# A change to a kernel

A Trainium2 kernel in raw Bass for eight cores. Each change is traced through the code before it is run; then its result is given, and at the end why.

## The inputs

From the reference program:

~~~python
D_MODEL = 1024
BATCH = 4
SEQ = 4096
DEPTH = 1
N_META = 16
CONV_WIDTH = D_MODEL
CONV_KERNEL = 31
POOL_WIDTH = D_MODEL
POOL_WINDOWS = (2, 4, 8, 16)
N_POOL_GROUPS = len(POOL_WINDOWS)
POOL_GROUP_DIM = POOL_WIDTH // N_POOL_GROUPS
N_BRANCHES = 2
D_FF = int(math.ceil(8 * D_MODEL / 3 / 256) * 256)
D_IN = 2 * CONV_WIDTH + POOL_WIDTH + N_BRANCHES * D_MODEL
RMS_EPS = 1e-6
LN_EPS = 1e-5
kernel_name = "hybrid_conv_pool_gated_encoder_block"
def setup_inputs(seed: int = 0) -> dict:
    key = jax.random.key(seed)
    ks = jax.random.split(key, 24)
    f32 = jnp.float32
    L, D = DEPTH, D_MODEL
    def nrm(k, shape, fan_in):
        return jax.random.normal(k, shape, f32) * (fan_in ** -0.5)
    def gain(k, shape):
        return 1.0 + 0.05 * jax.random.normal(k, shape, f32)
    return {
        "x": jax.random.normal(ks[0], (BATCH, SEQ, D), f32),
        "meta_tokens": jax.random.normal(ks[1], (N_META, D), f32),
        "g_mix": gain(ks[2], (L, D)),
        "w_in": nrm(ks[3], (L, D, D_IN), D),
        "b_gate": 0.02 * jax.random.normal(ks[4], (L, N_BRANCHES * D), f32),
        "w_dw": nrm(ks[5], (L, CONV_KERNEL, CONV_WIDTH), CONV_KERNEL),
        "b_dw": 0.02 * jax.random.normal(ks[6], (L, CONV_WIDTH), f32),
        "ln_g": gain(ks[7], (L, CONV_WIDTH)),
        "ln_b": 0.02 * jax.random.normal(ks[8], (L, CONV_WIDTH), f32),
        "w_conv_out": nrm(ks[9], (L, CONV_WIDTH, D), CONV_WIDTH),
        "w_pool": nrm(ks[10], (L, N_POOL_GROUPS, POOL_GROUP_DIM, POOL_GROUP_DIM), POOL_GROUP_DIM),
        "pool_scale": gain(ks[11], (L, POOL_WIDTH)),
        "w_pool_out": nrm(ks[12], (L, POOL_WIDTH, D), POOL_WIDTH),
        "w_o": nrm(ks[13], (L, D, D), D),
        "g_ffn": gain(ks[14], (L, D)),
        "w_ffn_gate": nrm(ks[15], (L, D, D_FF), D),
        "w_ffn_up": nrm(ks[16], (L, D, D_FF), D),
        "w_ffn_down": nrm(ks[17], (L, D_FF, D), D_FF),
        "g_final": gain(ks[18], (D,)),
    }
~~~

## The kernel

This version passes the check below.

~~~python
import numpy as np
import ml_dtypes
import concourse.bass as bass
import concourse.mybir as mybir
from concourse.bass_utils import run_bass_kernel_spmd
F32 = mybir.dt.float32
BF16 = mybir.dt.bfloat16
ALU = mybir.AluOpType
AF = mybir.ActivationFunctionType
D = 1024
KC = 8
SEQ = 4096
BATCH = 4
NMETA = 16
DFF = 2816
NFC = DFF // 128
NCORES = 8
TOK = 2048
TT = 1024
NT = TOK // TT
NB = TT // 512
HALO = 15
EXT = TT + 2 * HALO + 1
REPW = EXT - 3
EXTP = 1056
XROWS = TOK + 2 * HALO + 2
WINS = (2, 4, 8, 16)
RMS_EPS = 1e-6
LN_EPS = 1e-5
GRAN = 64
PSUM_G0 = 10_000_000
RING = 21
UNIT = 1024
PC_BGA, PC_BGB, PC_BDW, PC_LNG, PC_LNB, PC_PSC = 0, 8, 16, 24, 32, 40
PC_COLS = 48
P1_STEPS = ["v0", "v1", "p6", "v2", "p7", "c0", "v3", "c1", "w3", "p4", "v4", "c2", "p5", "v5", "c3", "w2",
            "p2", "v6", "c4", "v7", "c5", "p3", "w1", "p0", "c6", "w0", "p1", "c7"]
P2_STEPS = ["G0", "G1", "P0", "P1", "G2", "P2", "G3", "Y0.0", "Y1.0", "Y2.0", "Y0.1", "Y1.1", "Y2.1", "P3", "Y3.0", "Y3.1"]
for _c in range(4, KC):
    P2_STEPS += [f"G{_c}", f"P{_c}", f"Y{_c}.0", f"Y{_c}.1"]
START = """L3 I4 A0 B0 T0 I4 L4 A1 E0d W1 B1 T1 I4 L5 A2 E1d W1 B2 T2 A3 E2d B3 G00 T3 L6 A4 E3a W1 B4 H00 T4 L7 A5 E4d W1 B5
V00 G10 T5 C0 A6 E5a W1 B6 H10 G01 T6 A7 E6d W1 B7 V10 H01 T7 A8 E7a V01 B8 G11 H11 T8 W2 E8d G02 H02 V11 V02 R0
G12 H12 V12 S0""".split()
def unit_order():
    names = []
    for st in P1_STEPS:
        c = st[1:]
        if st[0] == "v":
            names += [f"val{c}", f"gate{c}"]
        elif st[0] == "p":
            names.append(f"pool{c}")
        elif st[0] == "c":
            names.append(f"cl{c}")
        elif st[0] == "w":
            names += [f"pr{2 * int(c)}", f"pr{2 * int(c) + 1}"]
    for st in P2_STEPS:
        c = st[1:].split(".")[0]
        if st[0] == "G":
            names += [f"gA{c}", f"gB{c}"]
        elif st[0] == "Y" and f"co{c}" not in names:
            names.append(f"co{c}")
    names += [f"wo{k}" for k in range(KC)]
    for f in range(NFC):
        names += [f"fg{f}", f"fu{f}"]
    names += [f"fd{h}_{t}" for h in range(2) for t in range(NFC // 2)]
    return names
UNITS = unit_order()
NU = len(UNITS)
class Prod:
    def __init__(self, sem, inc):
        self.sem = sem
        self.inc = inc
        self.count = 0
class Rec(Prod):
    def __init__(self, name, sem, is_pe=False):
        super().__init__(sem, 1)
        self.name = name
        self.is_pe = is_pe
        self.ops = []
        self.waited = {}
class Sched:
    def __init__(self, nc):
        self.nc = nc
        self.bases = {}
        self.lw = {}
        self.rd = {}
        self.gcache = {}
    def gran(self, ap):
        name = ap.tensor.name
        if name not in self.bases:
            return ()
        key = (name, ap.offset, tuple(ap.ap), str(ap.dtype))
        g = self.gcache.get(key)
        if g is not None:
            return g
        base = self.bases[name]
        esz = mybir.dt.size(ap.dtype)
        dims = [(int(s), int(c)) for (s, c) in list(ap.ap)[1:]]
        if not dims:
            dims = [(1, 1)]
        ls, lc = dims[-1]
        outer = dims[:-1]
        span = ((lc - 1) * abs(ls) + 1) * esz if ls != 0 else esz
        pitch, parts = int(ap.ap[0][0]), int(ap.ap[0][1])
        p0, free = (int(ap.offset) // pitch, int(ap.offset) % pitch) if pitch > 0 else (0, int(ap.offset))
        groups = range(p0 // 32, (p0 + parts - 1) // 32 + 1)
        offs = [free * esz]
        for (s, c) in outer:
            if s == 0 or c == 1:
                continue
            offs = [o + i * s * esz for o in offs for i in range(c)]
        gs = set()
        for o in offs:
            lo = (base + o)
            hi = lo + span
            gs.update(4 * t + q for t in range(lo // GRAN, (hi - 1) // GRAN + 1) for q in groups)
        g = frozenset(gs)
        self.gcache[key] = g
        return g
    def _deps(self, rg, wg, prod, val):
        deps = {}
        def upd(p, v):
            if deps.get(p, 0) < v:
                deps[p] = v
        lw, rd = self.lw, self.rd
        for g in rg:
            w = lw.get(g)
            if w is not None:
                upd(*w)
        for g in wg:
            w = lw.get(g)
            if w is not None:
                upd(*w)
            r = rd.get(g)
            if r:
                for p, v in r.items():
                    upd(p, v)
        for g in rg:
            r = rd.get(g)
            if r is None:
                rd[g] = {prod: val}
            else:
                r[prod] = val
        for g in wg:
            lw[g] = (prod, val)
            rd[g] = None
        return deps
    def _waits(self, rec, deps):
        for p, v in deps.items():
            if p is rec:
                if rec.is_pe:
                    continue
                assert v <= rec.count, "self-dependency on unsignaled op"
            if rec.waited.get(p, 0) >= v:
                continue
            rec.waited[p] = v
            rec.ops.append(("wait", p.sem, v))
    def _sets(self, reads, writes, xr, xw):
        rg = set(xr)
        for a in reads:
            rg.update(self.gran(a))
        wg = set(xw)
        for a in writes:
            wg.update(self.gran(a))
        return rg, wg
    def op(self, rec, fn, reads, writes, signal=True, xr=(), xw=()):
        rg, wg = self._sets(reads, writes, xr, xw)
        deps = self._deps(rg, wg, rec, rec.count + 1)
        self._waits(rec, deps)
        rec.ops.append(("ins", fn, signal))
        if signal:
            rec.count += 1
    def dma(self, rec, dsem, out_ap, in_ap, xr=(), xw=(), val=None):
        rg, wg = self._sets([in_ap], [out_ap], xr, xw)
        if val is None:
            val = dsem.count + 16
        deps = self._deps(rg, wg, dsem, val)
        self._waits(rec, deps)
        rec.ops.append(("dma", out_ap, in_ap, dsem.sem))
        dsem.count += 16
    def wait_prod(self, rec, prod):
        if prod.count > 0 and rec.waited.get(prod, 0) < prod.count:
            rec.waited[prod] = prod.count
            rec.ops.append(("wait", prod.sem, prod.count))
def replay(e, rec):
    for o in rec.ops:
        if o[0] == "wait":
            e.wait_ge(o[1], o[2])
        elif o[0] == "ins":
            r = o[1](e)
            if o[2]:
                r.then_inc(rec.sem, 1)
        else:
            e.dma_start(out=o[1], in_=o[2]).then_inc(o[3], 16)
def build_nc():
    nc = bass.Bass("TRN2", target_bir_lowering=False)
    S = Sched(nc)
    xe = nc.dram_tensor("xe", [XROWS, D], F32, kind="ExternalInput")
    wst = nc.dram_tensor("wst", [NU, 128, UNIT], F32, kind="ExternalInput")
    wp_d = nc.dram_tensor("wpt", [4, 128, 512], F32, kind="ExternalInput")
    pc_d = nc.dram_tensor("pc", [128, PC_COLS], F32, kind="ExternalInput")
    gb_d = nc.dram_tensor("gb", [128, 3 * D], F32, kind="ExternalInput")
    id_d = nc.dram_tensor("ident", [128, 128], BF16, kind="ExternalInput")
    ic_d = nc.dram_tensor("invc", [128, 32], F32, kind="ExternalInput")
    out_d = nc.dram_tensor("out", [TOK, D], F32, kind="ExternalOutput")
    base0 = (nc.sbuf_base + 63) // 64 * 64
    top = nc.sbuf_top
    def alloc_at(name, shape, dt, off):
        t = nc.alloc_sbuf_tensor_at(name, list(shape), dt, offset=off)
        S.bases[t.name] = off
        return t
    class Area:
        def __init__(self, start, end):
            self.cur = start
            self.end = end
        def get(self, name, shape, dt):
            size = int(np.prod(shape[1:])) * mybir.dt.size(dt)
            off = self.cur
            self.cur += (size + 63) // 64 * 64
            assert self.cur <= self.end, (name, self.cur, self.end)
            return alloc_at(name, shape, dt, off)
    fix = Area(base0, top)
    ring = [fix.get(f"wr{i}", [128, UNIT], BF16) for i in range(RING)]
    wpf = fix.get("wpf", [128, KC, D], BF16)
    uT = fix.get("uT", [128, KC, EXTP], BF16)
    gb = fix.get("gb_s", [128, 3, D], F32)
    pc = fix.get("pc_s", [128, PC_COLS], F32)
    ident = fix.get("ident_s", [128, 128], BF16)
    ones = fix.get("ones_s", [128, 128], F32)
    nhalf = fix.get("nhalf_s", [128, 16], F32)
    hsum = fix.get("hsum", [128, 8, 16], F32)
    lnst = fix.get("lnst", [128, 32], F32)
    invc = fix.get("invc_s", [128, 32], F32)
    NST = 12
    stats = fix.get("stats", [128, NST, 16], F32)
    tmp8 = fix.get("tmp8", [128, 16], F32)
    R0 = fix.cur
    NUB = 4
    ff = Area(R0, top)
    h1 = [ff.get(f"h1_{s}", [128, D], F32) for s in range(8)]
    vT = ff.get("vT", [128, KC, TT], BF16)
    f_start = ff.cur
    fT = ff.get("fT", [128, NFC, TT], BF16)
    f_end = ff.cur
    sgf = [ff.get(f"sgf{i}", [128, 512], F32) for i in range(2)]
    s_end = ff.cur
    xt = [ff.get(f"xt{i}", [128, D], F32) for i in range(3)]
    ub_start = ff.cur
    ub = [ff.get(f"ub{i}", [128, D], BF16) for i in range(NUB)]
    sqj = ff.get("sqj", [128, D], BF16)
    m0 = Area(R0, f_start)
    d_sb = m0.get("d_sb", [128, KC, NB, 512], F32)
    m2T = m0.get("m2T", [128, KC, TT], BF16)
    actT = alloc_at("actT", [128, KC, NB, 1024], BF16, R0)
    m1 = Area(f_start, f_end)
    aT = [m1.get(f"aT{i}", [128, EXTP], BF16) for i in range(3)]
    m1d = Area(ub_start, ub_start + NUB * 2048 + 2048)
    rep = [(m1 if i < 2 else m1d).get(f"rep{i}", [128, 4, EXTP], BF16) for i in range(3)]
    wpt = [m1.get(f"wpt{i}", [128, 512], F32) for i in range(2)]
    wps = [m1.get(f"wps{i}", [128, 512], BF16) for i in range(4)]
    s1 = m1.get("s1", [128, EXTP], F32)
    s2 = m1.get("s2", [128, EXTP], F32)
    psb = m1.get("psb", [128, EXTP], F32)
    m1b = Area(f_end, s_end)
    sg = [m1b.get(f"sg{i}", [128, 512], F32) for i in range(2)]
    m1c = Area(s_end, s_end + 12288)
    acc_s = m1c.get("acc_s", [128, NB, 512], F32)
    acc_q = m1c.get("acc_q", [128, NB, 512], F32)
    sq = [m1c.get(f"sq{i}", [128, 512], F32) for i in range(2)]
    m2 = Area(f_start, s_end)
    mergedT = m2.get("mergedT", [128, KC, TT], BF16)
    m2b = Area(ub_start, ub_start + NUB * 2048)
    sgA = [(m2 if i < 6 else m2b).get(f"sgA{i}", [128, 512], F32) for i in range(8)]
    sgB = [(m2 if i < 6 else m2b).get(f"sgB{i}", [128, 512], F32) for i in range(8)]
    tn = [m2.get(f"tn{i}", [128, 512], F32) for i in range(4)]
    psum = []
    for i in range(8):
        t = nc.alloc_psum_tensor(f"ps{i}", [128, 512], F32)
        S.bases[t.name] = PSUM_G0 * GRAN + i * 2048
        psum.append(t)
    psum_bf = [p.bitcast(BF16) for p in psum]
    bank = [0]
    def nb():
        b = bank[0]
        bank[0] = (b + 1) % 8
        return b
    def sem(name):
        return nc.alloc_semaphore(name)
    PE = Rec("pe", sem("s_pe"), is_pe=True)
    ACT = Rec("act", sem("s_act"))
    DVE = Rec("dve", sem("s_dve"))
    POOL = Rec("pool", sem("s_pool"))
    SP = Rec("sp", sem("s_sp"))
    gb_sem = [Prod(sem(f"d_gb{i}"), 16) for i in range(3)]
    tr_sem = [Prod(sem(f"d_tr{i}"), 16) for i in range(2)]
    wpt_sem = [Prod(sem(f"d_wpt{i}"), 16) for i in range(2)]
    cst = [Prod(sem(f"d_cst{i}"), 16) for i in range(3)]
    ring_sem = [Prod(sem(f"d_wr{i}"), 16) for i in range(RING)]
    xt_sem = [Prod(sem(f"d_xt{i}"), 16) for i in range(3)]
    xh_sem = [Prod(sem(f"d_xh{i}"), 16) for i in range(8)]
    out_sem = [Prod(sem(f"d_out{i}"), 16) for i in range(9)]
    rep_sem = [Prod(sem(f"d_rep{i}"), 16) for i in range(3)]
    def pcc(col, c):
        return pc[:, col + c:col + c + 1]
    seq = [n for i in range(NT) for n in range(NU) if i == 0 or not UNITS[n].startswith("pr")]
    wstate = {"next": 0, "li": 0, "freed": 0, "lead": 8}
    def load_next():
        li = wstate["next"]
        n = seq[li]
        S.dma(POOL, ring_sem[li % RING], ring[li % RING][:], wst.ap()[n])
        wstate["next"] = li + 1
    def prefetch(limit=None):
        end = min(len(seq), wstate["freed"] + RING)
        if limit is not None:
            end = min(end, wstate["next"] + limit)
        while wstate["next"] < end:
            load_next()
    def take(name):
        li = wstate["li"]
        assert UNITS[seq[li]] == name, (UNITS[seq[li]], name)
        assert li < wstate["next"], name
        wstate["li"] = li + 1
        return ring[li % RING]
    def rel(k=1):
        wstate["freed"] += k
        room = wstate["li"] + wstate["lead"] - wstate["next"]
        if room > 0:
            prefetch(min(room, k + 1))
    stat_i = [0]
    def stat_slot():
        i = stat_i[0]
        stat_i[0] = (i + 1) % NST
        return stats[:, i, :]
    def mm(out, lhsT, rhs, start, stop, signal):
        S.op(PE, lambda e: e.matmul(out, lhsT=lhsT, rhs=rhs, start=start, stop=stop),
             [lhsT, rhs], [out], signal=signal)
    def mm8(bk, w, rhs_of, n, cc=0):
        for k in range(KC):
            mm(psum[bk][:, 0:n], w[:, k * 128:(k + 1) * 128], rhs_of(k), k == 0, k == KC - 1, k == KC - 1)
    def rms_rstd(src, n):
        st = stat_slot()
        ms, rs, me = st[0:n, 0:1], st[0:n, 1:2], st[0:n, 2:3]
        S.op(ACT, lambda e: e.activation(out=sqj[0:n, :], in_=src, func=AF.Square, scale=1.0 / 32.0, accum_out=ms),
             [src], [sqj[0:n, :], ms])
        S.op(DVE, lambda e: e.tensor_scalar(out=me, in0=ms, scalar1=RMS_EPS, scalar2=None, op0=ALU.add), [ms], [me])
        S.op(POOL, lambda e: e.tensor_tensor(out=rs, in0=me, in1=nhalf[0:n, 0:1], op=ALU.pow), [me, nhalf[0:n, 0:1]], [rs])
        return rs
    def norm_chain(src, n, gidx, q):
        norm_scale(src, n, gidx, q, rms_rstd(src, n))
    def norm_scale(src, n, gidx, q, rs):
        u = ub[q][0:n, :]
        g_ap = gb[0:n, gidx, :]
        S.op(DVE, lambda e: e.scalar_tensor_tensor(out=u, in0=src, scalar=rs, in1=g_ap, op0=ALU.mult, op1=ALU.mult),
             [src, rs, g_ap], [u])
    def transpose_mm(n, q):
        b = nb()
        pb = psum_bf[b]
        idn = ident[0:n, 0:n]
        for k in range(KC):
            o = pb[:, k * 128:k * 128 + n]
            i_ = ub[q][0:n, k * 128:(k + 1) * 128]
            S.op(PE, lambda e, o=o, i_=i_: e.transpose(out=o, in_=i_, identity=idn), [i_, idn], [o],
                 signal=(k == KC - 1))
        return b
    def transpose_evict(n, dstT, col0, b, eng=None):
        pb = psum_bf[b]
        src3 = pb[:].rearrange("p (k c) -> p k c", k=KC)[:, :, 0:n]
        dst3 = dstT[:, :, col0:col0 + n]
        if eng is DVE:
            S.op(DVE, lambda e: e.tensor_copy(out=dst3, in_=src3), [src3], [dst3])
        else:
            S.op(ACT, lambda e: e.activation(out=dst3, in_=src3, func=AF.Copy), [src3], [dst3])
    def xbar_transpose(rec, dsem, out_ap, in_ap):
        rg, wg = S._sets([in_ap], [out_ap], (), ())
        S._waits(rec, S._deps(rg, wg, dsem, dsem.count + 16))
        dsem.count += 16
        rec.ops.append(("ins", lambda e: e.dma_start_transpose(out_ap, in_ap).then_inc(dsem.sem, 16), False))
    def norm_transpose(n, dstT, col0, q, eng=None):
        transpose_evict(n, dstT, col0, transpose_mm(n, q), eng)
    SUBS = [(r, min(128, EXT - r)) for r in range(0, EXT, 128)]
    xbuf = {}
    def s0_load(i, idx):
        r, n = SUBS[idx]
        row0 = i * TT + r
        if i == 0 and idx < 8:
            buf, sm = h1[idx], xh_sem[idx]
        else:
            buf, sm = xt[idx % 3], xt_sem[idx % 3]
        xbuf[(i, idx)] = buf
        n = (n + 15) // 16 * 16
        S.dma(SP, sm, buf[0:n, :], xe.ap()[row0:row0 + n, :])
    def s0_chain(i, idx):
        r, n = SUBS[idx]
        n = (n + 15) // 16 * 16
        norm_chain(xbuf[(i, idx)][0:n, :], n, 0, idx % NUB)
    def s0_transpose(i, idx):
        r, n = SUBS[idx]
        n = (n + 15) // 16 * 16
        xbar_transpose(SP, tr_sem[idx % 2], uT[:, :, r:r + n], ub[idx % NUB][0:n, :])
    COLS = [(0, 352), (352, 352), (704, 351)]
    vg_w = {}
    def half_mm(c, bi, w):
        if c not in vg_w:
            vg_w[c] = (take(f"val{c}"), take(f"gate{c}"))
        c0, n = COLS[bi]
        bk = nb()
        mm8(bk, vg_w[c][w], lambda k: uT[:, k, c0:c0 + n], n)
        return bk
    def vg_mm(c, bi):
        if bi == 0:
            vg_w.pop(c, None)
        bg = half_mm(c, bi, 1)
        return half_mm(c, bi, 0), bg
    def vg_evict(c, bi, banks):
        bv, bg = banks
        c0, n = COLS[bi]
        sgo = sg[bi % 2][:, 0:n]
        pgi, pvi = psum[bg][:, 0:n], psum[bv][:, 0:n]
        ao = aT[c % 3][:, c0:c0 + n]
        S.op(ACT, lambda e: e.activation(out=sgo, in_=pgi, func=AF.Tanh, scale=0.5), [pgi], [sgo])
        S.op(DVE, lambda e: e.scalar_tensor_tensor(out=ao, in0=sgo, scalar=1.0, in1=pvi, op0=ALU.add, op1=ALU.mult),
             [pvi, sgo], [ao])
    def vg_block(c, bi):
        vg_evict(c, bi, vg_mm(c, bi))
    def im2col(c):
        st = c % 3
        tot = rep_sem[st].count + 16 * 16
        for s_ in range(4):
            for j in range(4):
                o = rep[st][32 * s_:32 * s_ + 32, j, 0:REPW]
                i_ = aT[c % 3][32 * j:32 * j + 32, s_:s_ + REPW]
                S.dma(SP, rep_sem[st], o, i_, val=tot)
    def vg_done(c):
        rel(2)
        im2col(c)
    def conv(c):
        st = c % 3
        bia = pcc(PC_BDW, c)
        cl = take(f"cl{c}")
        for b in range(NB):
            bc = nb()
            for q in range(8):
                for j in range(4):
                    o = psum[bc][32 * j:32 * j + 32, :]
                    lt = cl[:, (j * 8 + q) * 32:(j * 8 + q + 1) * 32]
                    r_ = rep[st][:, j, b * 512 + 4 * q:b * 512 + 4 * q + 512]
                    S.op(PE, lambda e, o=o, lt=lt, r_=r_, q=q, j=j: e.matmul(
                        o, lhsT=lt, rhs=r_, start=(q == 0), stop=(q == 7), tile_position=(0, 32 * j)),
                        [lt, r_], [o], signal=(q == 7 and j == 3))
            dso, pci = d_sb[:, c, b, :], psum[bc][:]
            S.op(ACT, lambda e, dso=dso, pci=pci: e.activation(out=dso, in_=pci, func=AF.Identity, bias=bia, scale=0.5),
                 [pci, bia], [dso])
            sqo = acc_q[:, b, :] if c == 0 else sq[b][:]
            S.op(ACT, lambda e, dso=dso, sqo=sqo: e.activation(out=sqo, in_=dso, func=AF.Square), [dso], [sqo])
            if c > 0:
                a_s, a_q = acc_s[:, b, :], acc_q[:, b, :]
                p_s = d_sb[:, 0, b, :] if c == 1 else a_s
                S.op(DVE, lambda e, a_s=a_s, p_s=p_s, dso=dso: e.tensor_tensor(out=a_s, in0=p_s, in1=dso, op=ALU.add),
                     [p_s, dso], [a_s])
                S.op(DVE, lambda e, a_q=a_q, sqo=sqo: e.tensor_tensor(out=a_q, in0=a_q, in1=sqo, op=ALU.add),
                     [a_q, sqo], [a_q])
        rel(1)
    def poolcols(i, c):
        wp = take(f"pool{c}")
        for (c0, n) in COLS:
            bp = nb()
            mm8(bp, wp, lambda k: uT[:, k, c0:c0 + n], n)
            po, pi_ = psb[:, c0:c0 + n], psum[bp][:, 0:n]
            S.op(ACT, lambda e, po=po, pi_=pi_: e.activation(out=po, in_=pi_, func=AF.Copy), [pi_], [po])
        rel(1)
        g = c // 2
        w = WINS[g]
        srcb, width = psb, EXT
        step, tgl = 1, 0
        while step < w:
            dstb = (s1, s2)[tgl]
            nw = width - step
            a0, a1, do = srcb[:, 0:nw], srcb[:, step:step + nw], dstb[:, 0:nw]
            S.op(DVE, lambda e, do=do, a0=a0, a1=a1: e.tensor_tensor(out=do, in0=a0, in1=a1, op=ALU.add), [a0, a1], [do])
            srcb, width = dstb, nw
            step *= 2
            tgl ^= 1
        off = HALO - w // 2
        Sw, pm = srcb[:, off:off + TT], psb[:, HALO:HALO + TT]
        mo = m2T[:, c, :]
        S.op(DVE, lambda e: e.scalar_tensor_tensor(out=mo, in0=Sw, scalar=1.0 / w, in1=pm, op0=ALU.mult, op1=ALU.subtract),
             [Sw, pm], [mo])
        if i == NT - 1:
            Sw8 = srcb[:, off + TT - 8:off + TT]
            ic8 = invc[:, g * 8:(g + 1) * 8]
            p8 = psb[:, HALO + TT - 8:HALO + TT]
            t8 = tmp8[:, 0:8]
            mo8 = m2T[:, c, TT - 8:TT]
            S.op(DVE, lambda e: e.tensor_tensor(out=t8, in0=Sw8, in1=ic8, op=ALU.mult), [Sw8, ic8], [t8])
            S.op(DVE, lambda e: e.tensor_tensor(out=mo8, in0=t8, in1=p8, op=ALU.subtract), [t8, p8], [mo8])
    def wp_load(g):
        S.dma(SP, wpt_sem[g % 2], wpt[g % 2][:], wp_d.ap()[g])
    def wp_scale(g):
        for k in range(2):
            so, si, sc = wps[g][:, k * 256:(k + 1) * 256], wpt[g % 2][:, k * 256:(k + 1) * 256], pcc(PC_PSC, 2 * g + k)
            S.op(DVE, lambda e, so=so, si=si, sc=sc: e.tensor_scalar(out=so, in0=si, scalar1=sc, scalar2=None, op0=ALU.mult),
                 [si, sc], [so])
    def wpool(g):
        rows = [take(f"pr{2 * g + k}") for k in range(2)]
        for cc in range(2):
            for h in range(2):
                bw = nb()
                for k in range(2):
                    mm(psum[bw][:], wps[g][:, k * 256 + cc * 128:k * 256 + cc * 128 + 128],
                       rows[k][:, h * 512:(h + 1) * 512], k == 0, k == 1, k == 1)
                wo_, wi = wpf[:, 2 * g + cc, h * 512:(h + 1) * 512], psum[bw][:]
                S.op(ACT, lambda e, wo_=wo_, wi=wi: e.activation(out=wo_, in_=wi, func=AF.Copy), [wi], [wo_])
        rel(2)
    def ln_sums(b):
        bk = nb()
        for w, acc in ((0, acc_s), (1, acc_q)):
            for j in range(4):
                o = psum[bk][:, w * 4 + j:w * 4 + j + 1]
                mm(o, acc[:, b, j * 128:j * 128 + 128], ones[:, 0:1], True, True, w == 1 and j == 3)
        mean4, msq4, rstd4 = (lnst[:, b * 16 + 4 * k:b * 16 + 4 * k + 4] for k in range(3))
        ps4, pq4 = psum[bk][:, 0:4], psum[bk][:, 4:8]
        S.op(DVE, lambda e: e.tensor_scalar(out=mean4, in0=ps4, scalar1=1.0 / D, scalar2=None, op0=ALU.mult), [ps4], [mean4])
        S.op(DVE, lambda e: e.tensor_tensor(out=msq4, in0=mean4, in1=mean4, op=ALU.mult), [mean4], [msq4])
        S.op(DVE, lambda e: e.scalar_tensor_tensor(out=msq4, in0=pq4, scalar=1.0 / D, in1=msq4, op0=ALU.mult, op1=ALU.subtract),
             [pq4, msq4], [msq4])
        S.op(DVE, lambda e: e.tensor_scalar(out=msq4, in0=msq4, scalar1=LN_EPS, scalar2=None, op0=ALU.add), [msq4], [msq4])
        S.op(POOL, lambda e: e.tensor_tensor(out=rstd4, in0=msq4, in1=nhalf[:, 0:4], op=ALU.pow), [msq4, nhalf[:]], [rstd4])
    def ln_spread(b, w):
        src = lnst[:, b * 16 + 8 * w:b * 16 + 8 * w + 4]
        dg = tn[w * 2 + b][:]
        o3 = dg.rearrange("p (j t) -> p j t", j=4)
        i0 = ident[:].unsqueeze(1).to_broadcast([128, 4, 128])
        i1 = src.unsqueeze(2).to_broadcast([128, 4, 128])
        S.op(DVE, lambda e: e.tensor_tensor(out=o3, in0=i0, in1=i1, op=ALU.mult), [ident[:], src], [dg])
    def ln_bcast(b, w):
        bm = nb()
        dg = tn[w * 2 + b][:]
        mm(psum[bm][:], ones[:], dg, True, True, True)
        dst, pmi = (acc_s, acc_q)[w][:, b, :], psum[bm][:]
        S.op(ACT, lambda e: e.activation(out=dst, in_=pmi, func=AF.Copy), [pmi], [dst])
    ti = [0]
    lnq = []
    def ln_chunk(c, b):
        mean, rstd = acc_s[:, b, :], acc_q[:, b, :]
        t = tn[ti[0] % 4][:]
        ti[0] += 1
        dso, ao = d_sb[:, c, b, :], actT[:, c, b, 0:512]
        lg, lb = pcc(PC_LNG, c), pcc(PC_LNB, c)
        S.op(DVE, lambda e: e.tensor_tensor(out=t, in0=dso, in1=mean, op=ALU.subtract), [dso, mean], [t])
        S.op(DVE, lambda e: e.tensor_tensor(out=t, in0=t, in1=rstd, op=ALU.mult), [t, rstd], [t])
        S.op(ACT, lambda e: e.activation(out=ao, in_=t, func=AF.Silu, bias=lb, scale=lg), [t, lg, lb], [ao])
    def ln_step():
        if lnq:
            c, b = lnq.pop(0)
            ln_chunk(c, b)
    ln_plan = {
        (0, 0): (lambda: ln_sums(0),),
        (0, 1): (lambda: ln_sums(1),),
        (0, 2): (lambda: ln_spread(0, 0), lambda: ln_spread(0, 1)),
        (0, 3): (lambda: ln_bcast(0, 0), lambda: ln_spread(1, 0), lambda: ln_spread(1, 1)),
        (1, 0): (lambda: ln_bcast(0, 1), lambda: lnq.extend((k, 0) for k in range(KC))),
        (1, 1): (lambda: ln_bcast(1, 0),),
        (1, 2): (lambda: ln_bcast(1, 1), lambda: lnq.extend((k, 1) for k in range(KC))),
    }
    def gates(c):
        wa, wb = take(f"gA{c}"), take(f"gB{c}")
        g = 0
        for b in range(NB):
            c0 = HALO + b * 512
            for w, dst, col in ((wa, sgA, PC_BGA), (wb, sgB, PC_BGB)):
                bk = nb()
                mm8(bk, w, lambda k: uT[:, k, c0:c0 + 512], 512)
                o, p_, bia = dst[(c % 4) * 2 + b][:], psum[bk][:], pcc(col, c)
                S.op(ACT, lambda e, o=o, p_=p_, bia=bia: e.activation(out=o, in_=p_, func=AF.Tanh, bias=bia, scale=0.5),
                     [p_, bia], [o])
                for fn in ln_plan.get((c, g), ()):
                    fn()
                ln_step()
                g += 1
        rel(2)
    def pool_out(c):
        for b in range(NB):
            bk = nb()
            for k in range(KC):
                mm(psum[bk][:], wpf[:, k, c * 128:(c + 1) * 128], m2T[:, k, b * 512:(b + 1) * 512], k == 0, k == KC - 1, k == KC - 1)
            t, p_ = sgB[(c % 4) * 2 + b][:], psum[bk][:]
            S.op(DVE, lambda e, t=t, p_=p_: e.scalar_tensor_tensor(out=t, in0=t, scalar=1.0, in1=p_, op0=ALU.add, op1=ALU.mult),
                 [p_, t], [t])
            ln_step()
    co_w = {}
    def conv_out(c, b):
        if b == 0:
            co_w[c] = take(f"co{c}")
        w = co_w[c]
        bk = nb()
        mm8(bk, w, lambda k: actT[:, k, b, 0:512], 512)
        ta, tb, p_ = sgA[(c % 4) * 2 + b][:], sgB[(c % 4) * 2 + b][:], psum[bk][:]
        mo = mergedT[:, c, b * 512:(b + 1) * 512]
        S.op(DVE, lambda e: e.scalar_tensor_tensor(out=ta, in0=ta, scalar=1.0, in1=p_, op0=ALU.add, op1=ALU.mult), [ta, p_], [ta])
        S.op(DVE, lambda e: e.tensor_tensor(out=mo, in0=ta, in1=tb, op=ALU.add), [ta, tb], [mo])
        ln_step()
    def xres_load(i, s):
        r0 = i * TT + HALO + s * 128
        S.dma(SP, xt_sem[s % 3], xt[s % 3][:], xe.ap()[r0:r0 + 128, :])
    def wo_tile(i, s, wos):
        for h in range(2):
            bo = nb()
            for k in range(KC):
                mm(psum[bo][:], mergedT[:, k, s * 128:(s + 1) * 128], wos[k][:, h * 512:(h + 1) * 512],
                   k == 0, k == KC - 1, k == KC - 1 or (h == 1 and s == 7))
            ho, xi, poi = h1[s][:, h * 512:(h + 1) * 512], xt[s % 3][:, h * 512:(h + 1) * 512], psum[bo][:]
            S.op(DVE, lambda e, ho=ho, xi=xi, poi=poi: e.scalar_tensor_tensor(out=ho, in0=poi, scalar=0.5, in1=xi,
                                                                              op0=ALU.mult, op1=ALU.add), [poi, xi], [ho])
        if s + 3 < 8:
            xres_load(i, s + 3)
    ff_w = {}
    fi = [0]
    def ffn(f, b):
        if b == 0:
            ff_w[f] = (take(f"fg{f}"), take(f"fu{f}"))
        wg, wu = ff_w[f]
        bg, bu = nb(), nb()
        mm8(bg, wg, lambda k: vT[:, k, b * 512:(b + 1) * 512], 512)
        mm8(bu, wu, lambda k: vT[:, k, b * 512:(b + 1) * 512], 512)
        so, pgi, pui = sgf[fi[0] % 2][:], psum[bg][:], psum[bu][:]
        fi[0] += 1
        fo = fT[:, f, b * 512:(b + 1) * 512]
        S.op(ACT, lambda e: e.activation(out=so, in_=pgi, func=AF.Silu), [pgi], [so])
        S.op(DVE, lambda e: e.tensor_tensor(out=fo, in0=pui, in1=so, op=ALU.mult), [pui, so], [fo])
        if b == NB - 1:
            rel(2)
    def down(i, h):
        wd = []
        for s in range(8):
            bd = nb()
            for jf in range(NFC):
                t, j = jf // 2, jf % 2
                if s == 0 and j == 0:
                    wd.append(take(f"fd{h}_{t}"))
                last_use = s == 7 and j == 1
                mm(psum[bd][:], fT[:, jf, s * 128:(s + 1) * 128], wd[t][:, j * 512:(j + 1) * 512],
                   jf == 0, jf == NFC - 1, jf == NFC - 1 or last_use)
                if last_use and h == 0:
                    rel(1)
            ho, pdi = h1[s][:, h * 512:(h + 1) * 512], psum[bd][:]
            S.op(DVE, lambda e, ho=ho, pdi=pdi: e.tensor_tensor(out=ho, in0=pdi, in1=ho, op=ALU.add), [pdi, ho], [ho])
            sh = hsum[:, s, h:h + 1]
            S.op(ACT, lambda e, ho=ho, sh=sh: e.activation(out=sqj[:, 0:512], in_=ho, func=AF.Square, scale=1.0 / 32.0,
                                                           accum_out=sh), [ho], [sqj[:, 0:512], sh])
            if h == 1:
                st = stat_slot()
                me, rs = st[:, 0:1], st[:, 1:2]
                s0_, s1_ = hsum[:, s, 0:1], hsum[:, s, 1:2]
                S.op(DVE, lambda e, me=me, s0_=s0_, s1_=s1_: e.scalar_tensor_tensor(
                    out=me, in0=s0_, scalar=RMS_EPS, in1=s1_, op0=ALU.add, op1=ALU.add), [s0_, s1_], [me])
                S.op(POOL, lambda e, me=me, rs=rs: e.tensor_tensor(out=rs, in0=me, in1=nhalf[:, 0:1], op=ALU.pow),
                     [me, nhalf[:, 0:1]], [rs])
                r0 = i * TT + s * 128
                parts = 2 if (s == 7 and i == NT - 1) else 1
                w_ = D // parts
                for p_ in range(parts):
                    hs, gf = h1[s][:, p_ * w_:(p_ + 1) * w_], gb[:, 2, p_ * w_:(p_ + 1) * w_]
                    S.op(DVE, lambda e, hs=hs, rs=rs, gf=gf: e.scalar_tensor_tensor(out=hs, in0=hs, scalar=rs, in1=gf,
                                                                                    op0=ALU.mult, op1=ALU.mult), [hs, rs, gf], [hs])
                    S.dma((ACT, SP)[p_], (out_sem[s], out_sem[8])[p_], out_d.ap()[r0:r0 + 128, p_ * w_:(p_ + 1) * w_], hs)
        if h == 1:
            rel(NFC // 2)
    def run_p1(i, steps):
        for st in steps:
            k = int(st[1:])
            if st[0] == "v":
                for bi in range(3):
                    vg_block(k, bi)
                vg_done(k)
            elif st[0] == "p":
                poolcols(i, k)
            elif st[0] == "c":
                conv(k)
            elif i == 0:
                wpool(k)
    zt = alloc_at("zt", [128, 512], BF16, f_start)
    grow = alloc_at("grow", [1, D], F32, f_start + 1024)
    g_sem = Prod(sem("d_grow"), 16)
    S.dma(SP, g_sem, grow[:], gb_d.ap()[0:1, 0:D])
    s0_load(0, 0)
    S.dma(SP, cst[0], ident[:], id_d.ap())
    s0_load(0, 1)
    s0_load(0, 2)
    s0_load(0, 8)
    S.op(POOL, lambda e: e.memset(zt[:], 0.0), [], [zt[:]])
    S.op(POOL, lambda e: e.memset(nhalf[:], -0.5), [], [nhalf[:]])
    S.op(POOL, lambda e: e.memset(ones[:], 1.0), [], [ones[:]])
    warm_i, warm_o = nhalf[:, 0:1], stats[:, 0, 3:4]
    S.op(ACT, lambda e: e.activation(out=warm_o, in_=warm_i, func=AF.Silu), [warm_i], [warm_o])
    S.wait_prod(POOL, xh_sem[0])
    prefetch(2)
    def idle_mm(k):
        b_ = nb()
        for j in range(k):
            mm(psum[b_][:], zt[:, 0:128], zt[:], True, True, j == k - 1)
    idle_mm(4)
    for h in range(2):
        b_ = nb()
        g_i, g_p, g_o = grow[:, h * 512:(h + 1) * 512], psum[b_][:], gb[:, 0, h * 512:(h + 1) * 512]
        mm(g_p, ones[0:1, :], g_i, True, True, True)
        S.op(DVE, lambda e, g_o=g_o, g_p=g_p: e.tensor_copy(out=g_o, in_=g_p), [g_p], [g_o])
    rs0 = {}
    def row_a(k):
        r, n = SUBS[k]
        rs0[k] = rms_rstd(xbuf[(0, k)][0:n, :], n)
    def row_b(k):
        r, n = SUBS[k]
        norm_scale(xbuf[(0, k)][0:n, :], n, 0, k % NUB, rs0[k])
    tb = {}
    def row_t(k):
        tb[k] = transpose_mm(SUBS[k][1], k % NUB)
    def row_e(k, eng):
        r, n = SUBS[k]
        transpose_evict(n, uT, r, tb[k], eng)
    vb = {}
    for st in START:
        k = int(st[1])
        if st[0] == "L":
            S.wait_prod(SP, xh_sem[k - 3])
            s0_load(0, k)
        elif st[0] == "C":
            S.dma(SP, cst[1], pc[:], pc_d.ap())
            wp_load(3)
            wp_load(2)
        elif st[0] == "S":
            wp_scale(3)
            wp_scale(2)
            wp_load(1)
            wp_load(0)
        elif st[0] == "W":
            prefetch(k)
        elif st[0] == "G":
            vb[st] = half_mm(k, int(st[2]), 1)
        elif st[0] == "H":
            vb[st] = half_mm(k, int(st[2]), 0)
        elif st[0] == "V":
            vg_evict(k, int(st[2]), (vb["H" + st[1:]], vb["G" + st[1:]]))
        elif st[0] == "I":
            idle_mm(int(st[1:]))
        elif st[0] == "R":
            im2col(k)
        elif st[0] == "E":
            row_e(k, DVE if st[2] == "d" else ACT)
        else:
            {"A": row_a, "B": row_b, "T": row_t}[st[0]](k)
    for i in range(NT):
        if i == 0:
            rel(2)
            im2col(1)
            rel(2)
        else:
            run_p1(i, P1_STEPS[:2])
        for st in P1_STEPS[2:]:
            run_p1(i, [st])
            if i == 0 and st == "c0":
                wp_scale(1)
                wp_scale(0)
            if i == 0 and st == "c3":
                wstate["lead"] = RING
        if i == 0:
            S.dma(SP, cst[2], invc[:], ic_d.ap())
            S.dma(SP, gb_sem[1], gb[:, 1, :], gb_d.ap()[:, D:2 * D])
            S.dma(SP, gb_sem[2], gb[:, 2, :], gb_d.ap()[:, 2 * D:3 * D])
        if i == 0:
            hb = pc[:, PC_BGA:PC_BGA + 16]
            S.op(DVE, lambda e: e.tensor_scalar(out=hb, in0=hb, scalar1=0.5, scalar2=None, op0=ALU.mult), [hb], [hb])
        for st in P2_STEPS:
            c = int(st[1])
            if st[0] == "G":
                gates(c)
            elif st[0] == "P":
                pool_out(c)
            else:
                conv_out(c, int(st[3]))
                if st[3] == "1":
                    rel(1)
            if st == "Y2.1":
                for s in range(3):
                    xres_load(i, s)
        assert not lnq
        wos = [take(f"wo{k}") for k in range(KC)]
        prs = None
        for s in range(8):
            wo_tile(i, s, wos)
            if s >= 1:
                norm_scale(h1[s - 1][:], 128, 1, (s - 1) % NUB, prs)
            prs = rms_rstd(h1[s][:], 128)
            if s >= 2:
                norm_transpose(128, vT, (s - 2) * 128, (s - 2) % NUB)
        norm_scale(h1[7][:], 128, 1, 7 % NUB, prs)
        rel(8)
        ffn(0, 0)
        norm_transpose(128, vT, 6 * 128, 6 % NUB)
        ffn(1, 0)
        norm_transpose(128, vT, 7 * 128, 7 % NUB)
        ffn(2, 0)
        ffn(0, 1)
        ffn(1, 1)
        ffn(2, 1)
        nxt = i + 1 < NT
        if nxt:
            s0_load(i + 1, 0)
            s0_load(i + 1, 1)
            s0_load(i + 1, 2)
            s0_chain(i + 1, 0)
        for f in range(3, NFC):
            ffn(f, 0)
            ffn(f, 1)
            idx = (f - 3) // 2
            if nxt and f % 2 == 0 and idx < 9:
                if idx + 1 < 9:
                    s0_chain(i + 1, idx + 1)
                s0_transpose(i + 1, idx)
                if idx + 3 < 9:
                    s0_load(i + 1, idx + 3)
        down(i, 0)
        down(i, 1)
    for q in range(9):
        S.wait_prod(ACT, out_sem[q])
    with nc.Block() as block:
        @block.tensor
        def _(e):
            replay(e, PE)
        @block.scalar
        def _(e):
            replay(e, ACT)
        @block.vector
        def _(e):
            replay(e, DVE)
        @block.gpsimd
        def _(e):
            replay(e, POOL)
        @block.sync
        def _(e):
            replay(e, SP)
    return nc
def _weight_units(inputs):
    f32 = np.float32
    def sl(w, c0):
        return np.asarray(w, f32)[0][:, c0:c0 + 128].reshape(KC, 128, 128).transpose(1, 0, 2).reshape(128, UNIT)
    where = {"val": ("w_in", 0), "gate": ("w_in", D), "pool": ("w_in", 2 * D), "gA": ("w_in", 3 * D), "gB": ("w_in", 4 * D),
             "co": ("w_conv_out", 0), "fg": ("w_ffn_gate", 0), "fu": ("w_ffn_up", 0)}
    wst = np.zeros((NU, 128, UNIT), f32)
    wdw = np.asarray(inputs["w_dw"], f32)[0]
    wpad = np.concatenate([wdw, np.zeros((1, D), f32)], 0).reshape(8, 4, KC, 4, 32)
    for n, name in enumerate(UNITS):
        key = name.rstrip("0123456789")
        if name.startswith("fd"):
            h, t = (int(v) for v in name[2:].split("_"))
            rows = np.asarray(inputs["w_ffn_down"], f32)[0][256 * t:256 * t + 256, 512 * h:512 * h + 512]
            wst[n] = rows.reshape(2, 128, 512).transpose(1, 0, 2).reshape(128, UNIT)
            continue
        idx = int(name[len(key):])
        if key == "cl":
            blk = wpad[:, :, idx]
            for s_ in range(4):
                for ch in range(32):
                    wst[n].reshape(128, 4, 8, 32)[32 * s_ + ch, :, :, ch] = blk[:, s_, :, ch].T
        elif key == "pr":
            wst[n] = np.asarray(inputs["w_pool_out"], f32)[0][128 * idx:128 * idx + 128]
        elif key == "wo":
            wst[n] = np.asarray(inputs["w_o"], f32)[0][128 * idx:128 * idx + 128]
        else:
            w, c0 = where[key]
            wst[n] = sl(inputs[w], c0 + 128 * idx)
    return wst
def _host_inputs(inputs):
    f32 = np.float32
    x = np.asarray(inputs["x"], f32)
    meta = np.asarray(inputs["meta_tokens"], f32)
    def fm(v):
        return np.ascontiguousarray(np.asarray(v, f32).reshape(KC, 128).T)
    pc = np.zeros((128, PC_COLS), f32)
    bg = np.asarray(inputs["b_gate"], f32)[0]
    pc[:, PC_BGA:PC_BGA + 8] = fm(bg[:D])
    pc[:, PC_BGB:PC_BGB + 8] = fm(bg[D:])
    pc[:, PC_BDW:PC_BDW + 8] = fm(inputs["b_dw"][0])
    pc[:, PC_LNG:PC_LNG + 8] = fm(inputs["ln_g"][0])
    pc[:, PC_LNB:PC_LNB + 8] = fm(inputs["ln_b"][0])
    pc[:, PC_PSC:PC_PSC + 8] = fm(inputs["pool_scale"][0])
    gb = np.stack([np.asarray(inputs["g_mix"], f32)[0], np.asarray(inputs["g_ffn"], f32)[0],
                   np.asarray(inputs["g_final"], f32)], 0).reshape(1, 3 * D)
    gb = np.ascontiguousarray(np.broadcast_to(gb, (128, 3 * D)))
    ident = np.eye(128, dtype=ml_dtypes.bfloat16)
    T = SEQ + NMETA
    wpt = np.asarray(inputs["w_pool"], f32)[0].transpose(0, 2, 1).reshape(4, 2, 128, 256).transpose(0, 2, 1, 3).reshape(4, 128, 512)
    shared = {"wst": _weight_units(inputs), "wpt": np.ascontiguousarray(wpt), "pc": pc, "gb": gb, "ident": ident,}
    maps = []
    for core in range(NCORES):
        b, half = core // 2, core % 2
        xe = np.zeros((XROWS, D), f32)
        if half == 0:
            xe[0:HALO] = meta[NMETA - HALO:NMETA]
            xe[HALO:] = x[b, 0:TOK + HALO + 2]
        else:
            xe[0:HALO + TOK] = x[b, TOK - HALO:SEQ]
        invc = np.zeros((128, 32), f32)
        for g, w in enumerate(WINS):
            left = w // 2
            right = w - 1 - left
            for jj in range(8):
                if half == 0:
                    cnt = w
                else:
                    t = T - 8 + jj
                    cnt = min(t + right + 1, T) - max(t - left, 0)
                invc[:, g * 8 + jj] = 1.0 / cnt
        m = dict(shared)
        m["xe"] = xe
        m["invc"] = invc
        maps.append(m)
    return maps
_NC_CACHE = {}
def kernel(**inputs):
    maps = _host_inputs(inputs)
    if "nc" not in _NC_CACHE:
        _NC_CACHE["nc"] = build_nc()
    nc = _NC_CACHE["nc"]
    res = run_bass_kernel_spmd(nc, maps, core_ids=list(range(NCORES)))
    out = np.empty((BATCH, SEQ, D), np.float32)
    for core in range(NCORES):
        b, half = core // 2, core % 2
        out[b, half * TOK:(half + 1) * TOK] = res.results[core]["out"]
    return out
~~~

## The check

Each version is built for the chip and then run in the instruction-level simulator with its race detector on. The run must end, and the outputs must be finite and agree with the reference within bounds. A version can fail by a data race, a semaphore race, a deadlock, NaN or inf, wrong values, a read of memory that it has not written, or a refusal by the build. The simulator fills memory that was never written with NaN and refuses most reads of bytes that still belong to an earlier tile.

## Change 1, to the kernel above

~~~diff
--- before.py
+++ after.py
@@ -38,8 +38,8 @@
 P2_STEPS = ["G0", "G1", "P0", "P1", "G2", "P2", "G3", "Y0.0", "Y1.0", "Y2.0", "Y0.1", "Y1.1", "Y2.1", "P3", "Y3.0", "Y3.1"]
 for _c in range(4, KC):
     P2_STEPS += [f"G{_c}", f"P{_c}", f"Y{_c}.0", f"Y{_c}.1"]
-START = """L3 I4 A0 B0 T0 I4 L4 A1 E0d W1 B1 T1 I4 L5 A2 E1d W1 B2 T2 A3 E2d B3 G00 T3 L6 A4 E3a W1 B4 H00 T4 L7 A5 E4d W1 B5
-V00 G10 T5 C0 A6 E5a W1 B6 H10 G01 T6 A7 E6d W1 B7 V10 H01 T7 A8 E7a V01 B8 G11 H11 T8 W2 E8d G02 H02 V11 V02 R0
+START = """L3 B0 T0 I4 L4 A1 E0d B1 T1 I4 L5 A2 E1d B2 T2 A3 E2d B3 G00 T3 L6 A4 E3a W1 B4 H00 T4 L7 A5 E4d W1 B5
+V00 T5 C0 A6 E5a B6 G01 T6 A7 E6d W1 B7 H01 T7 A8 E7a V01 W1 B8 G10 T8 W2 H10 E8d G02 H02 V10 G11 H11 V02 R0 V11
 G12 H12 V12 S0""".split()
 def unit_order():
     names = []
@@ -292,7 +292,7 @@
     POOL = Rec("pool", sem("s_pool"))
     SP = Rec("sp", sem("s_sp"))
     gb_sem = [Prod(sem(f"d_gb{i}"), 16) for i in range(3)]
-    tr_sem = [Prod(sem(f"d_tr{i}"), 16) for i in range(2)]
+    tr_sem = [Prod(sem(f"d_tr{i}"), 16) for i in range(17)]
     wpt_sem = [Prod(sem(f"d_wpt{i}"), 16) for i in range(2)]
     cst = [Prod(sem(f"d_cst{i}"), 16) for i in range(3)]
     ring_sem = [Prod(sem(f"d_wr{i}"), 16) for i in range(RING)]
@@ -323,6 +323,8 @@
         return ring[li % RING]
     def rel(k=1):
         wstate["freed"] += k
+        if wstate["lead"] < RING:
+            S._waits(POOL, {PE: PE.count})
         room = wstate["li"] + wstate["lead"] - wstate["next"]
         if room > 0:
             prefetch(min(room, k + 1))
@@ -396,7 +398,7 @@
     def s0_transpose(i, idx):
         r, n = SUBS[idx]
         n = (n + 15) // 16 * 16
-        xbar_transpose(SP, tr_sem[idx % 2], uT[:, :, r:r + n], ub[idx % NUB][0:n, :])
+        xbar_transpose(SP, tr_sem[idx], uT[:, :, r:r + n], ub[idx % NUB][0:n, :])
     COLS = [(0, 352), (352, 352), (704, 351)]
     vg_w = {}
     def half_mm(c, bi, w):
@@ -613,6 +615,8 @@
                                                                               op0=ALU.mult, op1=ALU.add), [poi, xi], [ho])
         if s + 3 < 8:
             xres_load(i, s + 3)
+    def v_transpose(s):
+        xbar_transpose(SP, tr_sem[9 + s], vT[:, :, s * 128:(s + 1) * 128], ub[s % NUB][:])
     ff_w = {}
     fi = [0]
     def ffn(f, b):
@@ -698,12 +702,6 @@
         b_ = nb()
         for j in range(k):
             mm(psum[b_][:], zt[:, 0:128], zt[:], True, True, j == k - 1)
-    idle_mm(4)
-    for h in range(2):
-        b_ = nb()
-        g_i, g_p, g_o = grow[:, h * 512:(h + 1) * 512], psum[b_][:], gb[:, 0, h * 512:(h + 1) * 512]
-        mm(g_p, ones[0:1, :], g_i, True, True, True)
-        S.op(DVE, lambda e, g_o=g_o, g_p=g_p: e.tensor_copy(out=g_o, in_=g_p), [g_p], [g_o])
     rs0 = {}
     def row_a(k):
         r, n = SUBS[k]
@@ -717,6 +715,18 @@
     def row_e(k, eng):
         r, n = SUBS[k]
         transpose_evict(n, uT, r, tb[k], eng)
+    idle_mm(2)
+    gbp = []
+    for h in range(2):
+        b_ = nb()
+        g_i, g_p = grow[:, h * 512:(h + 1) * 512], psum[b_][:]
+        mm(g_p, ones[0:1, :], g_i, True, True, True)
+        gbp.append(g_p)
+    for h in range(2):
+        g_p, g_o = gbp[h], gb[:, 0, h * 512:(h + 1) * 512]
+        S.op(DVE, lambda e, g_o=g_o, g_p=g_p: e.tensor_copy(out=g_o, in_=g_p), [g_p], [g_o])
+        if h == 0:
+            row_a(0)
     vb = {}
     for st in START:
         k = int(st[1])
@@ -790,14 +800,13 @@
             if s >= 1:
                 norm_scale(h1[s - 1][:], 128, 1, (s - 1) % NUB, prs)
             prs = rms_rstd(h1[s][:], 128)
-            if s >= 2:
-                norm_transpose(128, vT, (s - 2) * 128, (s - 2) % NUB)
+            if s >= 1:
+                v_transpose(s - 1)
         norm_scale(h1[7][:], 128, 1, 7 % NUB, prs)
+        v_transpose(7)
         rel(8)
         ffn(0, 0)
-        norm_transpose(128, vT, 6 * 128, 6 % NUB)
         ffn(1, 0)
-        norm_transpose(128, vT, 7 * 128, 7 % NUB)
         ffn(2, 0)
         ffn(0, 1)
         ffn(1, 1)
~~~

### Trace

1. The hunks, in order.
- `START`: `A0` and the first `I4` leave; `G10`, `H10`, `V10`, `G11`, `H11`, `V11` and `R0` move; fewer `W1`. Touches ring slots, the bank rotation, `sg`, `aT`.
- `tr_sem` grows from 2 to 17 semaphores.
- `rel`: POOL waits on `PE.count` while `lead < RING`.
- `s0_transpose` uses `tr_sem[idx]`, idx 0..8.
- New `v_transpose(s)`: crossbar transpose from `ub[s % 4]` into `vT[:, :, s*128:(s+1)*128]`, on SP, `tr_sem[9 + s]`.
- The `gb[:, 0]` broadcast moves down: `idle_mm(2)`, two matmuls, two DVE copies, `row_a(0)` between the copies.
- The w_o loop: `norm_transpose` into `vT` gives way to `v_transpose`, all eight before `ffn(0, 0)`.

2. Weight supply. Does `assert li < wstate["next"]` hold in `take`? `prefetch(2)` loads `val0`, `gate0`, so `next` = 2 and `G00` takes li 0, 1. `W1` after `E3a` gives 3, after `E4d` 4, after `E6d` 5, after `V01` 6. `G10` is the first use of c = 1 and takes li 2, 3 with `next` = 6. `W2` gives 8. The first `rel(2)` has li = 4, room = 4 + 8 − 8 = 4 and loads 3; the second has room 1 and ends at `next` = 12. `p6` takes li 4. The assert holds.

3. Bank rotation. `idle_mm(2)` takes bank 0, the broadcast banks 1, 2. The tracker orders a bank's rewrite only if the reader is recorded first, so each allocation is listed.
- T0=3, I4=4, E0 reads 3, T1=5, I4=6, E1 reads 5, T2=7, E2, G00=0, T3=1, E3, H00=2, T4=3, E4, V00 reads 2 and 0.
- T5=4, E5, G01=5, T6=6, E6, H01=7, T7=0, E7, V01 reads 7 and 5.
- G10=1, T8=2, H10=3, E8 reads 2, G02=4, H02=5, V10 reads 3 and 1.
- G11=6, H11=7, V02 reads 5 and 4, V11 reads 7 and 6, G12=0, H12=1, V12.

No bank is handed out again before its eviction is recorded. Banks 1 and 2 were read by the two copies before T3 and H00.

4. Are the `uT` columns written before each matmul? Block 0 (0:352) needs E0..E2, recorded before G00. Block 1 (352:704) needs E2..E5; E5 precedes G01. Block 2 (704:1055) needs E5..E8; `SUBS[8]` is (1024, 31), and E8 precedes G02. `ub` reuse: B4 follows T0, B5 follows T1, B8 follows T4. `R0` reads `aT[0]` up to column 3 + 1052 = 1055, after V00, V01, V02. `im2col(1)` comes after V12. `sg[0]` serves V10, V02, V12 in turn; each ACT rewrite gets a wait on the DVE reader through `rd`. All closed by recorded order.

5. The moved broadcast. `row_a(0)` sets `rs0[0]` before `B0`, and both copies of `gb[:, 0]` are recorded before `B0`. The read of `h1[0]` waits `xh_sem[0]` ≥ 16, `nhalf` is set by the earlier POOL memset, `grow` arrives on `g_sem`. The two DVE copies read different banks, and `row_a(0)` touches only SBUF. The removed block's waits reappear in the new one.

6. The wait in `rel`. `_waits` with p = PE and rec = POOL appends `wait_ge(s_pe, PE.count)`. That count covers only signalled matmuls already recorded, whose own dependencies are on earlier recorded ops, so no cycle forms. POOL's queue merely stalls longer before its next load.

7. Semaphore counts. Changed total: 5 + 3 + 17 + 2 + 3 + 21 + 3 + 8 + 9 + 3 + 1 = 75, under the 256 per core that the Trainium skill page "Trainium Kernel Development and Optimization" gives. `tr_sem[0..8]` are used once (tile 1), reaching 16. `tr_sem[9 + s]` reaches 16 in tile 0 and 32 in tile 1. Could ≥ 32 be met by mixed increments? The second DMA on SP carries a write-after-write dependency `lw[g] = (tr_sem[9+s], 16)` or one on a later writer, plus the waits on PE readers of `vT`, which themselves waited for 16. One transfer at a time is in flight per semaphore.

8. `v_transpose` operands. Source `ub` is bf16, 128 partitions; destination SBUF, 3-D [128, 8, 128], row start offsets s·256 + k·2048 bytes from a 64-aligned base. The DMA page "DMA: Bandwidth & Descriptors" asks for an HWDGE queue, 2-byte dtype, partitions a multiple of 16, 32-byte alignment: all met. The partition comes from dim 0 and k steps 1024 elements within the row. Column k·128 + p of `ub` lands at `vT[p, k, token]`, the layout the PE path produced via `pb[:, k*128:...]`; the call has the form of `s0_transpose`. All transposes stay on SP, one stream, so the two-stream warning does not apply.

9. Ordering around `vT`. `vT` spans R0 + 32768 to R0 + 49152; `m2T` starts after `d_sb` (8·2·512·4 = 32768 bytes), so the two alias. `xbar_transpose` passes `out_ap` to `_sets`, and `gran` expands k over 8 offsets of 256 bytes, so SP waits on the PE readers in `pool_out` (tagged with the signalled k = 7 matmul) and on the DVE writer. At s = 1 the order is `norm_scale(h1[0])` into `ub[0]`, then `v_transpose(0)` waiting on DVE. At s = 5, `norm_scale(h1[4])` rewrites `ub[0]` and waits `tr_sem[9]` ≥ 16 via `rd`. The step after the loop writes `ub[3]` from `h1[7]` after `tr_sem[12]`, then `v_transpose(7)`. `ffn(0, 0)` reads columns 0:512, waiting `tr_sem[9..12]`; `ffn(0, 1)` waits `tr_sem[13..16]`. In tile 1, `poolcols` rewriting `m2T` finds `lw` and `rd` and waits.

10. `ub` aliases. `rep[2]` and `sgA/sgB[6..7]` share the `ub` area. `s0_chain(1, 0)` rewrites `ub[0]` after `rd` holds `tr_sem[13]`. A later write to `rep[2]` finds either a newer DVE writer or the transpose reader in the table. One subtlety: `rd[g]` is keyed by producer, and each transpose of a tile now has its own producer, so none overwrites another's reader entry. SP neighbours are `xres_load` DMAs; `v_transpose(s−1)` waits for DVE work that needs only loads issued earlier on SP (`xres_load(s+3)` is recorded ahead of it), so the queue cannot block on itself.

11. Weighing. No step reached a fault. The riskiest new access is the crossbar write into `vT` over `m2T` and its read of the rotating `ub`; `S._waits(rec, S._deps(rg, wg, dsem, dsem.count + 16))` closes both, and the separate semaphores remove any sharing. The reordered start keeps banks and ring slots consistent. The version is expected to pass.

Verdict before the run: it passes the check (chance of passing: 88 in 100).

### Result

The version passed the check. It also gave the right result on a Trainium2 chip.

## Why change 1 passed

A near version failed with a semaphore race:

~~~text
SemaphoreRace: PE (I-2293) waits for semaphore $108 d_tr0 >= 32, which can be met by SP (I-10598) (incremented it to 16), SP (I-10608) (incremented it to 32) and also by SP (I-10598) (incremented it to 16), SP (I-10616) (incremented it to 48): on hardware the wait may pass after either.
~~~

From that version to this one:

~~~diff
--- before.py
+++ after.py
@@ -293,5 +293,5 @@
     SP = Rec("sp", sem("s_sp"))
     gb_sem = [Prod(sem(f"d_gb{i}"), 16) for i in range(3)]
-    tr_sem = [Prod(sem(f"d_tr{i}"), 16) for i in range(2)]
+    tr_sem = [Prod(sem(f"d_tr{i}"), 16) for i in range(17)]
     wpt_sem = [Prod(sem(f"d_wpt{i}"), 16) for i in range(2)]
     cst = [Prod(sem(f"d_cst{i}"), 16) for i in range(3)]
@@ -399,5 +399,5 @@
         r, n = SUBS[idx]
         n = (n + 15) // 16 * 16
-        xbar_transpose(SP, tr_sem[idx % 2], uT[:, :, r:r + n], ub[idx % NUB][0:n, :])
+        xbar_transpose(SP, tr_sem[idx], uT[:, :, r:r + n], ub[idx % NUB][0:n, :])
     COLS = [(0, 352), (352, 352), (704, 351)]
     vg_w = {}
@@ -617,5 +617,5 @@
             xres_load(i, s + 3)
     def v_transpose(s):
-        xbar_transpose(SP, tr_sem[s % 2], vT[:, :, s * 128:(s + 1) * 128], ub[s % NUB][:])
+        xbar_transpose(SP, tr_sem[9 + s], vT[:, :, s * 128:(s + 1) * 128], ub[s % NUB][:])
     ff_w = {}
     fi = [0]
~~~

The riskiest place is the completion count of the eight crossbar transposes into `vT`, issued close together on SP. The Trainium skill page "DMA: Bandwidth & Descriptors" gives the rule: completion is not FIFO per issuing engine, and two DMAs in flight on one semaphore can fill each other's count. The message agrees with it.

With `tr_sem[s % 2]`, s = 0, 2, 4 raise `d_tr0` to 16, 32, 48, likely I-10598, I-10608 and I-10616. `ffn(0, 0)` reads `vT` columns 0:512, and `_deps` keeps the largest value per producer, so PE (I-2293) waits ≥ 32. `v_transpose(4)` follows the DVE rewrite of `ub[0]`, which waited only for ≥ 16. No wait puts it behind s = 2, so s = 0 and s = 4 can reach 32 while columns 256:384 are still landing.

`tr_sem[9 + s]`, out of `range(17)`, gives each transpose of a tile its own semaphore. Its tile-1 reuse follows the `pool_out` matmuls, which PE issues after it waited for 16.

The earlier kernel had `tr_sem[idx % 2]` in `s0_transpose`. The printed lines show no wait ordering idx + 2 behind idx there. The two are eight `ffn` calls apart. `tr_sem[idx]` removes that sharing as well.

The trace in hindsight. Step 7 decided it by asking whether mixed increments could meet a wait on `tr_sem`, the fault the near version shows. Its total of 75 semaphores recounts, as do the ring counts in step 2 (`next` = 12) and the banks in step 3. Step 8 took the layout of the 3-D `vT` destination from the form of `s0_transpose`, and the code of `dma_start_transpose` is not printed. The right result on the chip settles that layout. A version that changes only `s0_transpose` back to shared semaphores is not run.

To carry over. When a change turns engine work into several DMAs issued close together, list per semaphore which DMAs can be in flight at once. Check that each wait value can be reached only by the transfers the waiter needs; one semaphore per in-flight transfer ensures it.
